# A change to a kernel

A Trainium2 kernel in raw Bass. Each change is traced through the code before it is run; then its result is given, and at the end why.

## The inputs

From the reference program:

~~~python
D_MODEL = 2048
BATCH = 1
SEQ = 256
DEPTH = 1
CONV_CH = 1024
CONV_K = 31
N_HEADS = 8
QK_NOPE = 128
QK_ROPE = 64
V_HEAD = 128
QK_HEAD = QK_NOPE + QK_ROPE
Q_LORA = 768
KV_LORA = 512
ATTN_CH = N_HEADS * V_HEAD
MIX_WIDTH = CONV_CH + ATTN_CH
IN_COLS = 2 * CONV_CH + Q_LORA + KV_LORA + QK_ROPE
ROPE_THETA = 10000.0
Q_BLOCK = 128
D_FF = ((8 * D_MODEL // 3 + 255) // 256) * 256
EPS = 1e-6
MIX_WIDTH_2 = D_MODEL
HEAD_DIM = 128
ATTN_WIDTH = MIX_WIDTH_2 // 2
ATTN_HEADS = ATTN_WIDTH // HEAD_DIM
KV_HEADS = 2
GQA_GROUP = ATTN_HEADS // KV_HEADS
WINDOW = 128
ATTN_BLOCK = 128
GLA_WIDTH = MIX_WIDTH_2 - ATTN_WIDTH
GLA_HEADS = 4
GLA_KEY_WIDTH = GLA_WIDTH // 2
GLA_DK = GLA_KEY_WIDTH // GLA_HEADS
GLA_DV = GLA_WIDTH // GLA_HEADS
GLA_DECAY_RANK = 16
GLA_GATE_NORMALIZER = 16.0
GLA_CHUNK = 64
D_FF_2 = 5632
CONV_WIDTH = 3
NORM_EPS = 1e-6
IN_TOTAL = sum(IN_WIDTHS)
_drawn_inputs = setup_inputs
def setup_inputs(seed=0):
    out = dict(first_inputs(seed))
    for name, value in second_inputs(seed + 1).items():
        if name != "x":
            out[name + "_2"] = value
    return out
def setup_inputs(seed=0):
    import zlib
    import numpy as np
    out = dict(_drawn_inputs(seed))
    spreads = {}
    factors = {'conv_ln_b': 3.958,
     'norm1_g_2': 5.277,
     'attn_q_norm_g_2': 8.0,
     'attn_k_norm_g_2': 8.0,
     'attn_sink_2': 8.0,
     'gla_ba_fwd_2': 7.547,
     'gla_ba_bwd_2': 7.451,
     'gla_out_norm_g_2': 8.0,
     'norm2_g_2': 5.915,
     'conv_b_2': 6.333}
    for name, (base, spread) in spreads.items():
        noise = np.random.default_rng([zlib.crc32(name.encode()), seed]).standard_normal(out[name].shape)
        drawn = base * np.exp(spread * noise) if base else spread * noise
        out[name] = __import__('jax').numpy.asarray(drawn.astype(out[name].dtype))
    for name, factor in factors.items():
        out[name] = (out[name] * factor).astype(out[name].dtype)
    return out
~~~

## The kernel

This version passes the check below. Parts that the changes do not touch are left out, as marked.

~~~python
from contextlib import ExitStack
import numpy as np
import concourse.bass as bass
from concourse import mybir
F32 = mybir.dt.float32
F32R = mybir.dt.float32r
I32 = mybir.dt.int32
ALU = mybir.AluOpType
ACT = mybir.ActivationFunctionType
X = mybir.AxisListType.X
P = 128
SEQ = 256
TOK = SEQ // P
DM = 2048
KD = DM // P
NB = 512
EPS = 1e-6
RING = 4
MASKED = -3.0e38
CONV = 1024
CC = CONV // P
TAPS = 31
HEADS = 8
NOPE, ROPE, VD = 128, 64, 128
QKH = NOPE + ROPE
QL, KVL = 768, 512
QC, KVC = QL // P, KVL // P
Z1 = QL + KVL + ROPE
# ... lines 29 to 32 left out
HD = 128
KVH = 2
GH, DK, DV, RANK, CHUNK = 4, 128, 256, 16, 64
# ... lines 36 to 41 left out
def _phase(blocks, tiles, width):
    start = len(SHAPES)
    SHAPES.extend([(kc, width(b)) for b in range(blocks) for kc in tiles])
    return start
IN1_COLS = [(0, 512), (1024, 512), (512, 512), (1536, 512), (2048, 448), (2496, 448), (2944, 448)]
# ... lines 47 to 53 stand in the diff
T_IN2 = _phase(10, [2] * 8, lambda b: W2)
T_OUT2 = _phase(4, [2] * 8, lambda b: NB)
# ... lines 56 to 62 stand in the diff
F_XT3 = F_FF1 + 2 * FB
F_MIX2, F_XT4 = F_XT3 + 8, F_XT3 + 16
GAINS = [("pre_mix_norm", KD), ("q_norm", QC), ("kv_norm", KVC), ("conv_b", CC), ("conv_ln_g", CC),
         ("conv_ln_b", CC), ("conv_out_norm", CC), ("attn_out_norm", CC), ("pre_ffn_norm", KD),
         ("norm1_g_2", KD), ("norm2_g_2", KD)]
G_AT, _n = {}, 0
for _name, _k in GAINS:
    G_AT[_name] = _n
    _n += _k
G_ROWS = _n
def build(nc, a, out):
    ctx = ExitStack()
    with ctx:
        def sb(name, shape, dt=F32):
            return ctx.enter_context(nc.sbuf_tensor(name, shape, dt))
        def overlay(tensors, stay=False):
            inner = ExitStack()
            got = [inner.enter_context(nc.sbuf_tensor(n, s, d)) for n, s, d in tensors]
            if stay:
                ctx.push(inner)
            else:
                inner.close()
            return got
        def sem(name):
            return ctx.enter_context(nc.semaphore(name))
        x_sb = sb("x_sb", [P, TOK, DM])
        raw = sb("raw", [P, RING, 2, NB])
# ... lines 90 to 92 left out
        ones = sb("ones", [P, P])
        gains = sb("gains", [P, G_ROWS])
        convw = sb("convw", [P, TAPS * CC])
# ... lines 96 to 105 left out
        ms = sb("ms", [P, 64])
        rstd = sb("rstd", [P, 64])
# ... lines 108 to 112 left out
        y_dn, _, grow_dn = overlay([("y_dn", [P, TOK * DM], F32), ("under_grow", [P, DM], F32), ("grow_dn", [P, DM], F32)])
# ... lines 114 to 117 left out
        hT_hi = sb("hT_hi", [P, KD, SEQ], F32R)
        hT_lo = sb("hT_lo", [P, KD, SEQ], F32R)
        z1, uT, cv, q1, kv1, attn1, qkT, qpeT, att1_s, att1_p, kpe, kpeT = overlay([
            ("z1", [P, TOK, Z1], F32), ("uT", [P, CC, SEQ + TAPS - 1], F32), ("cv", [P, CC, SEQ], F32),
            ("q1", [P, TOK, HEADS * QKH], F32), ("kv1", [P, TOK, DM], F32), ("attn1", [P, TOK, CONV], F32),
            ("qkT", [P, 2, 2, SEQ], F32), ("qpeT", [ROPE, 2, SEQ], F32), ("att1_s", [P, 2, 3 * P], F32),
            ("att1_p", [P, 2, 3 * P], F32), ("kpe", [P, TOK, ROPE], F32), ("kpeT", [ROPE, SEQ], F32)])
        taken = sum([TOK * Z1, CC * (SEQ + TAPS - 1), CC * SEQ, TOK * HEADS * QKH, TOK * DM, TOK * CONV,
                     4 * SEQ, 2 * SEQ, 6 * P, 6 * P, TOK * ROPE, SEQ])
# ... lines 127 to 133 stand in the diff
            ("gqk", [P, 2, HD], F32), ("gla_g", [P, DV], F32)])
        taken = TOK * Z2 + 8 * NB + 2 * GH * SEQ + 6 * GH * SEQ
        _, lrT, wa2 = overlay([("under_lr", [P, taken], F32), ("lrT", [RANK + 1, 2, SEQ], F32),
                               ("wa2", [RANK + 1, 2, NB], F32)])
        rows, = overlay([("rows", [P, 8, P], F32)])
        trig_t, = overlay([("under_trig", [P, 8 * P], F32), ("trig_t", [P, 4, TOK * 96], F32)])[1:]
# ... lines 140 to 142 left out
        ps = ctx.enter_context(nc.psum_tensor("ps", [P, 8, NB], F32))
# ... lines 144 to 149 left out
        raw_landed = [sem(f"raw_landed{s}") for s in range(RING)]
        hi_ready, lo_ready, tile_used = sem("hi_ready"), sem("lo_ready"), sem("tile_used")
        gemm_free = [sem("gemm_free0"), sem("gemm_free1")]
        tp_ready, tp_hi, tp_free = sem("tp_ready"), sem("tp_hi"), sem("tp_free")
        x_landed, params_landed, late_landed, grow_landed, out_landed = (
            sem("x_landed"), sem("params_landed"), sem("late_landed"), sem("grow_landed"), sem("out_landed"))
        rows_landed = sem("rows_landed")
        ident_ready, consts_ready, masks_ready = sem("ident_ready"), sem("consts_ready"), sem("masks_ready")
        rows_T, gains_ready = sem("rows_T"), sem("gains_ready")
# ... lines 159 to 173 stand in the diff
            sem("aT_hi_ready"), sem("aT_ready"), sem("conv2_step"))
        gl_mm, gl_act, gl_dve = sem("gl_mm"), sem("gl_act"), sem("gl_dve")
        fac_exp, fac_ready = sem("fac_exp"), sem("fac_ready")
        g_AT, g_at, g_KT, g_kt, g_SS, g_st, g_O, g_o = (
            sem("g_AT"), sem("g_at"), sem("g_KT"), sem("g_kt"), sem("g_SS"), sem("g_st"), sem("g_O"), sem("g_o"))
        mix2_ready, gate2_ready = sem("mix2_ready"), sem("gate2_ready")
        def chunks(w):
            return w[0].rearrange("(c p) n -> p c n", p=P)
        w_in, w_uq, w_ukv, w_out = chunks(a["w_in"]), chunks(a["w_uq"]), chunks(a["w_ukv"]), chunks(a["w_out"])
# ... lines 183 to 187 left out
        def cols(n, w=NB):
            return bass.ts(n, w)
        def in_sbuf(eng, B, base=0):
            eng.wait_ge(gemm_free[B % 2], base + B // 2 + 1)
        def last_of(b, d):
            return b.rearrange("p h (c s) -> p (h c) s", s=CHUNK)[:, :, CHUNK - 1 if d == 0 else 0]
        def gla_sum(d, c):
            bank, i = {(0, 0): (2, 0), (0, 2): (2, 1), (1, 2): (3, 0), (0, 1): (4, 0), (1, 3): (4, 1), (1, 1): (6, 0)}[d, c]
# ... lines 196 to 198 left out
        ss4 = ss[:, 56:64]
        block = ctx.enter_context(nc.Block())
        @block.sync
        def _(sp):
            for t in range(TOK):
                sp.dma_start(x_sb[:, t, :], a["x"][0, t * P:(t + 1) * P, :]).then_inc(x_landed, 16)
            def load(c0, step, w, k0, at):
                kc, width = SHAPES[c0]
                s = c0 % RING
                if c0 >= RING:
                    sp.wait_ge(lo_ready, c0 - RING + 1 + step)
                sp.dma_start(raw[:, s, :kc, :width], w[:, k0:k0 + kc, at]).then_inc(raw_landed[s], 16)
# ... lines 211 to 215 left out
            def rows_phase(c0, w, tiles):
                T = len(tiles)
                load_block(c0, 0, w, tiles, cols(0))
                with sp.Fori(1, 4) as n:
                    load_block(c0, n * T, w, tiles, cols(n))
            for b, (n0, width) in enumerate(IN1_COLS):
                load_block(T_IN1 + 8 * b, 0, w_in, [2] * 8, slice(n0, n0 + width))
            for b in range(3):
# ... lines 224 to 230 stand in the diff
            with sp.Fori(0, FB) as j:
                ff1(j)
            rows_phase(T_DN1, w_down, DN_TILES)
            for b, n in enumerate(B2_ORDER):
                load_block(T_IN2 + 8 * b, 0, w_in2, [2] * 8, slice(n * W2, (n + 1) * W2))
            rows_phase(T_OUT2, w_out2, [2] * 8)
            with sp.Fori(0, FB) as j:
# ... lines 238 to 240 left out
            for n in range(4):
                sp.wait_ge(row_y, 9 + n)
# ... lines 243 to 245 left out
        R = {}
        at = 0
# ... lines 248 to 252 left out
        def r_count(name):
            return R_ORDER.index(name) + 1
        def r_of(tensor, name, lo=0, n=None):
            at, k = R[name]
            return tensor[:, at + lo:at + lo + (k - lo if n is None else n)]
        @block.gpsimd
        def _(pool):
            count = [0]
            def step(ins):
                count[0] += 1
                ins.then_inc(pool_step, 1)
                pool.wait_ge(pool_step, count[0])
# ... lines 265 to 269 left out
            for at, sign in ((0, 1), (2 * P, 1), (3 * P, -1)):
                step(pool.affine_select(out=masks[:, at:at + P], in_=masks[:, at:at + P], compare_op=ALU.is_ge,
                                        fill=MASKED, base=0, pattern=[[-sign, P]], channel_multiplier=sign))
            for d, (m, c) in enumerate([(-1, 1), (1, -1)]):
                step(pool.affine_select(out=tri[:, d, :], in_=tri[:, d, :], compare_op=ALU.is_ge, fill=0.0,
                                        base=0, pattern=[[c, P]], channel_multiplier=m))
                step(pool.affine_select(out=tri[:, d, 0:CHUNK], in_=tri[:, d, 0:CHUNK], compare_op=ALU.is_ge,
                                        fill=0.0, base=CHUNK - 1, pattern=[[0, CHUNK]], channel_multiplier=-1))
                step(pool.affine_select(out=tri[:, d, CHUNK:P], in_=tri[:, d, CHUNK:P], compare_op=ALU.is_ge,
                                        fill=0.0, base=-CHUNK, pattern=[[0, CHUNK]], channel_multiplier=1))
            step(pool.tensor_copy(gmask[:], tri[:]))
            step(pool.affine_select(out=gmask[:, 1, :], in_=gmask[:, 1, :], compare_op=ALU.is_gt, fill=0.0,
# ... lines 282 to 293 stand in the diff
                kc, width = SHAPES[c0]
                s = c0 % RING
                pe.wait_ge(lo_ready, c0 + 1 + step)
                for k in range(kc):
                    for t in range(TOK):
                        o = banks(t, width)
                        first, last = start and k == 0, stop and k == kc - 1
                        xh, xl = A[0][:, k0 + k, t * P:(t + 1) * P], A[1][:, k0 + k, t * P:(t + 1) * P]
                        wh, wl = w_hi[:, s, k, :width], w_lo[:, s, k, :width]
                        pe.matmul(o, xh, wh, start=first, stop=False)
                        pe.matmul(o, xh, wl, start=False, stop=False)
                        mm = pe.matmul(o, xl, wh, start=False, stop=last)
                mm.then_inc(tile_used, 1)
            def pair(p):
                return lambda t, width: ps[:, 2 * p + t, :width]
            H = (hT_hi, hT_lo)
            def fill(F, src, n, wait=None):
                if F >= 4:
                    pe.wait_ge(tp_free, F - 3)
                for k in range(2):
                    for t in range(TOK):
                        mm = pe.transpose(ps[:, 4 + F % 4, k * SEQ + t * P:k * SEQ + (t + 1) * P],
                                          src[:, t, (2 * n + k) * P:(2 * n + k + 1) * P], ident[:])
                mm.then_inc(tp_ready, 1)
            def with_fills(c0, F, src, ready, banks):
# ... lines 319 to 321 left out
                for n in range(8):
                    pe.wait_ge(tp_free, F + n + 1)
# ... lines 324 to 382 left out
            def up_tiles(first, lo, hi):
                for g in range(lo, hi):
                    b, n = divmod(g, 3)
                    B = 7 + b
# ... lines 387 to 395 left out
            for b in range(4):
                B = 10 + b
# ... lines 398 to 440 left out
            def attn1_PV(h):
# ... lines 442 to 447 left out
                pe.matmul(ps[:, b + 3, VD:2 * VD], pT[2], v[1], start=False, stop=True).then_inc(at_PV, 1)
# ... lines 449 to 451 left out
            for h in range(HEADS + 1):
                if h + 1 < HEADS:
                    attn1_T(h + 1)
                if h < HEADS:
                    attn1_S(h)
# ... lines 457 to 485 stand in the diff
                    gemm_tile(c0 + n, step, A, k0, banks, n == 0, n == len(tiles) - 1)
                    k0 += tiles[n]
            def rows_rest(c0, A, tiles):
# ... lines 489 to 498 stand in the diff
                for n in range(lo, hi):
                    gemm_tile(c0 + n, step, H, 2 * n, pair(p), n == 0, n == 7)
            def ff1_turn(j):
                pe.wait_ge(gemm_free[1], G_FF1 + 1 + j)
                for f in range(2):
                    pe.wait_ge(tp_free, F_FF1 + f - 1 + 2 * j)
# ... lines 505 to 512 left out
            with pe.Fori(1, FB) as j:
                pe.wait_ge(gemm_free[0], G_FF1 + j)
# ... lines 515 to 517 left out
                pe.wait_ge(gemm_free[1], G_FF1 + j)
                ff_tiles(T_FF1 + 8, 16 * j, 1, 0, 8)
            A = (aT_hi, aT_lo)
            pe.wait_ge(gemm_free[0], G_FF1 + FB)
# ... lines 522 to 524 left out
            pe.wait_ge(tp_free, F_XT3)
# ... lines 526 to 552 left out
            for d in range(2):
                for h in range(GH):
                    for t in range(TOK):
                        at = h * SEQ + t * P
# ... lines 557 to 564 left out
            for i, c0 in enumerate((QG, KG)):
                for h in range(GH):
                    for t in range(TOK):
                        at = h * SEQ + t * P
# ... lines 569 to 700 left out
            with pe.Fori(1, FB) as j:
                pe.wait_ge(gemm_free[0], G_FF2 + j)
# ... lines 703 to 706 left out
                pe.wait_ge(gemm_free[1], G_FF2 + j)
# ... lines 708 to 711 left out
            pe.wait_ge(gemm_free[0], G_FF2 + FB)
# ... lines 713 to 720 left out
        def _(act):
            done = [0]
            def split_hi(c0, step):
# ... lines 724 to 726 left out
                if c0 >= RING:
                    act.wait_ge(tile_used, c0 - RING + 1 + step)
                act.activation(w_hi[:, s, :kc, :width], raw[:, s, :kc, :width], ACT.Copy).then_inc(hi_ready, 1)
            def hi_upto(n):
                for g in range(done[0], n):
                    split_hi(g, 0)
                done[0] = n
            def hi_tiles(c0, step, lo, hi):
                for g in range(c0 + lo, c0 + hi):
                    split_hi(g, step)
            count = [0]
            def step(ins):
                count[0] += 1
                ins.then_inc(act_step, 1)
                act.wait_ge(act_step, count[0])
            def fill_hi(F, dst, k, gain=None, bank=None):
                act.wait_ge(tp_ready, F + 1)
                b = 4 + F % 4
                for i in range(2):
                    at = G_AT[gain[0]] + gain[1] + i if gain else None
                    ins = act.activation(dst[:, k + i, :], ps[:, b, i * SEQ:(i + 1) * SEQ], ACT.Copy,
                                         **({"scale": gains[:, at:at + 1]} if gain else {}))
                ins.then_inc(tp_hi, 1)
# ... lines 750 to 755 left out
            taps = a["conv_w"][0].rearrange("k (c p) -> (k c) p", p=P)
            act.dma_start(rows[:, 1, :], taps[0:P, :]).then_inc(params_landed, 16)
            act.dma_start(rows[0:TAPS * CC - P, 2, :], taps[P:TAPS * CC, :]).then_inc(params_landed, 16)
# ... lines 759 to 762 left out
            act.dma_start(invf[:], a["inv_freq"].to_broadcast([P, 96])).then_inc(params_landed, 16)
# ... lines 764 to 766 left out
            act.dma_start(sinkb[:], a["attn_sink_2"].to_broadcast([P, HEADS])).then_inc(params_landed, 16)
# ... lines 768 to 783 left out
            def scaled(B, gend, dst, name, at, width, func=ACT.Copy, free=True):
                act.wait_ge(tile_used, gend)
                for t in range(TOK):
                    ins = act.activation(dst(t), ps[:, 2 * (B % 2) + t, :width], func, scale=r_of(rstd, name, at + t, 1))
                ins.then_inc(gemm_free[B % 2], 1)
# ... lines 789 to 813 left out
            def z1_block(b):
                act.wait_ge(tile_used, T_IN1 + 8 * (b + 5))
                for t in range(TOK):
                    ins = act.activation(z1[:, t, b * 448:(b + 1) * 448], ps[:, 2 * (b % 2) + t, :448], ACT.Copy,
                                         scale=r_of(rstd, "x0", t, 1))
# ... lines 819 to 853 left out
            def attn_exp(h, h0, src, scale):
                e = h % 2
                act.wait_ge(at_max, h0 + h + 1)
                for t in range(TOK):
                    ins = act.activation(src(e, t), src(e, t), ACT.Exp, bias=amax[:, e, t, 2:3], scale=scale,
                                         accum_out=asum[:, e, 0, t:t + 1])
# ... lines 860 to 867 left out
            for h in range(HEADS + 1):
                if h + 1 < HEADS:
                    attn1_qk(h + 1)
                if h >= 1:
                    attn_pT(h - 1, 0, lambda e: att1_p[:, e, :], 3)
# ... lines 873 to 918 stand in the diff
                    ins = squares(junk(t), x_sb[:, t, :], name, t)
                ins.then_inc(sq_done, 1)
            def with_fills(c0, F, gain):
                hi_upto(c0 + 4)
                for n in range(4):
                    fill_hi(F + n, hT_hi, 2 * n, (gain, 2 * n))
# ... lines 925 to 929 left out
            act.wait_ge(rstd_ready, r_count("x1"))
            def silu1(j):
                act.wait_ge(tile_used, T_FF1 + 8 + 16 * j)
                for t in range(TOK):
                    ins = act.activation(gate_s[:, t, :], ps[:, t, :], ACT.Silu, scale=r_of(rstd, "x1", t, 1))
                ins.then_inc(gemm_free[0], 1)
            def turn_hi(j):
                for f in range(2):
                    act.wait_ge(tp_ready, F_FF1 + f + 1 + 2 * j)
                    act.activation(aT_hi_flat[:, bass.ts(2 * j + f, 2 * SEQ)], ps[:, 4 + f, :], ACT.Copy).then_inc(tp_hi, 1)
# ... lines 940 to 943 left out
            with act.Fori(1, FB) as j:
# ... lines 945 to 947 left out
                act.wait_ge(gemm_free[1], G_FF1 + j)
                silu1(j)
                hi_tiles(T_FF1, 16 * j, 11, 16)
            done[0] = T_DN1
            hi_upto(T_DN1 + 7)
            turn_hi(FB - 1)
            act.dma_start(grow_dn[:], a["post_ffn_norm"].to_broadcast([P, DM])).then_inc(grow_landed, 16)
            hi_upto(T_DN1 + 24)
# ... lines 956 to 966 stand in the diff
            act.dma_start(gla_g[:], a["gla_out_norm_g_2"].to_broadcast([P, DV])).then_inc(late_landed, 16)
            for d, name in enumerate(("fwd", "bwd")):
                act.dma_start(wa2[0:RANK, d, :], a[f"gla_wa2_{name}_2"][0]).then_inc(late_landed, 16)
                act.dma_start(wa2[RANK:RANK + 1, d, :], a[f"gla_ba_{name}_2"]).then_inc(late_landed, 16)
            with_fills(T_IN2, F_XT3, "norm1_g_2")
            x_squares(4, lambda t: fac[:, t].rearrange("p a h s -> p (a h s)")[:, 0:DM], "x2")
            act.wait_ge(rstd_ready, r_count("x2"))
            def z2_block(p):
                n = B2_ORDER[p]
                act.wait_ge(tile_used, T_IN2 + 8 * (p + 1))
                for t in range(TOK):
                    ins = act.activation(z2[:, t, n * W2:(n + 1) * W2], ps[:, 2 * (p % 2) + t, :W2], ACT.Copy,
                                         scale=r_of(rstd, "x2", t, 1))
                ins.then_inc(gemm_free[p % 2], 1)
# ... lines 981 to 995 left out
            act.activation(gb[:, 0], gb[:, 0], ACT.Ln, bias=1.0).then_inc(gl_act, 1)
# ... lines 997 to 1009 left out
            for i in range(2):
                act.activation(qT2[:, 2 * i:2 * i + 2, :], ps[:, 4 + i, :].rearrange("p (h s) -> p h s", h=2), ACT.Copy,
                               scale=float(DK) ** -0.5)
# ... lines 1013 to 1072 left out
            for n in range(8):
                F = F_MIX2 + n
# ... lines 1075 to 1140 left out
        def _(dve):
            done = [0]
# ... lines 1143 to 1146 left out
                dve.wait_ge(hi_ready, c0 + 1 + step)
                dve.tensor_tensor(w_lo[:, s, :kc, :width], raw[:, s, :kc, :width],
                                  w_hi[:, s, :kc, :width].bitcast(F32), ALU.subtract).then_inc(lo_ready, 1)
            def lo_upto(n):
                for g in range(done[0], n):
                    split_lo(g, 0)
                done[0] = n
            def lo_tiles(c0, step, lo, hi):
                for g in range(c0 + lo, c0 + hi):
                    split_lo(g, step)
            def step(ins):
                count[0] += 1
                ins.then_inc(dve_step, 1)
                dve.wait_ge(dve_step, count[0])
            def fill_lo(F, hi, lo, k, gain=None):
                dve.wait_ge(tp_hi, F + 1)
                b = 4 + F % 4
                for i in range(2):
                    src = ps[:, b, i * SEQ:(i + 1) * SEQ]
                    h = hi[:, k + i, :].bitcast(F32)
                    if gain:
                        at = G_AT[gain[0]] + gain[1] + i
                        ins = dve.scalar_tensor_tensor(out=lo[:, k + i, :], in0=src, scalar=gains[:, at:at + 1],
                                                       in1=h, op0=ALU.mult, op1=ALU.subtract)
                    else:
                        ins = dve.tensor_tensor(lo[:, k + i, :], src, h, ALU.subtract)
                ins.then_inc(tp_free, 1)
            def mean_sq(name, width, src=None):
                dve.tensor_scalar(r_of(ms, name), r_of(ss, name) if src is None else src, 1.0 / width, EPS, ALU.mult,
                                  ALU.add).then_inc(ms_ready, 1)
            dve.memset(ones[:], 1.0).then_inc(consts_ready, 1)
            dve.memset(minus_half[:], -0.5).then_inc(consts_ready, 1)
            step(dve.memset(uT[:, :, 0:TAPS - 1], 0.0))
            for n in range(4):
                if n == 0:
                    dve.wait_ge(gains_ready, 1)
# ... lines 1183 to 1198 left out
            dve.wait_ge(gains_ready, 3)
# ... lines 1200 to 1214 left out
            def gate_u(g):
                dve.wait_ge(gemm_free[1], g + 1)
                dve.tensor_tensor(a_s, a_s, sg_s, ALU.mult).then_inc(u_ready, 1)
            gate_u(0)
            lo_upto(23)
            dve.wait_ge(trig_abs, 1)
            dve.tensor_scalar(tt[2], tt[1], -1.0, float(np.pi / 2), ALU.mult, ALU.add).then_inc(trig_arg, 1)
            tap = [0]
# ... lines 1223 to 1234 stand in the diff
                    if j == 0:
# ... lines 1236 to 1258 stand in the diff
            dve.tensor_scalar(ms[:, at:at + 2], ss[:, at:at + 2], 1.0 / QL, EPS, ALU.mult, ALU.add)
            dve.tensor_scalar(ms[:, at + 2:at + 4], ss[:, at + 2:at + 4], 1.0 / KVL, EPS, ALU.mult,
                              ALU.add).then_inc(ms_ready, 1)
            lo_upto(62)
            for n in range(2):
# ... lines 1264 to 1270 stand in the diff
                t1, t2 = tmp
                dve.tensor_tensor(t1, x1, cos, ALU.mult)
                step(dve.tensor_tensor(t2, x2, sin, ALU.mult))
                dve.tensor_tensor(dst[:, :, :, 0:half], t1, t2, ALU.subtract)
                step(dve.tensor_tensor(dst[:, :, :, half:2 * half], x2, cos, ALU.mult))
                step(dve.tensor_tensor(t1, x1, sin, ALU.mult))
                dve.tensor_tensor(dst[:, :, :, half:2 * half], dst[:, :, :, half:2 * half], t1, ALU.add).then_inc(sem_done, 1)
# ... lines 1278 to 1298 left out
            def attn_out(h, h0, dst):
                b, e = 4 * (h % 2), h % 2
                dve.wait_ge(at_PV, h0 + h + 1)
# ... lines 1302 to 1304 left out
            for h in range(HEADS + 1):
                if h < HEADS:
                    attn1_max(h)
                if h >= 1:
                    e = (h - 1) % 2
                    dve.wait_ge(at_exp, h)
                    step(dve.reciprocal(asum[:, e, 1, :], asum[:, e, 0, :]))
                    taps(4)
                    attn_out(h - 1, 0, lambda t: attn1[:, t, (h - 1) * VD:h * VD])
# ... lines 1314 to 1353 stand in the diff
                    ins = dve.scalar_tensor_tensor(out=y[:, bass.ts(2 * n + t, NB)], in0=ps_flat[:, bass.ts(2 * n + t, NB)],
# ... lines 1355 to 1363 stand in the diff
                    for t in range(TOK):
                        ins = dve.scalar_tensor_tensor(out=x_sb[:, t, cols(n)], in0=y[:, bass.ts(2 * n + t, NB)],
                                                       scalar=r_of(rstd, name, t, 1), in1=x_sb[:, t, cols(n)],
                                                       op0=ALU.mult, op1=ALU.add)
                    ins.then_inc(x_new, 1)
            def with_fills(c0, F, gain):
                for n in range(4):
                    fill_lo(F + n, hT_hi, hT_lo, 2 * n, (gain, 2 * n))
                    lo_upto(c0 + n + 1)
# ... lines 1373 to 1388 stand in the diff
            lo_upto(T_FF1 + 16)
            dve.wait_ge(rstd_ready, r_count("x1"))
            def product(j):
                dve.wait_ge(gemm_free[0], G_FF1 + 1 + j)
                dve.wait_ge(tile_used, T_FF1 + 16 + 16 * j)
                for t in range(TOK):
                    ins = dve.scalar_tensor_tensor(out=prod_s[:, t, :], in0=ps[:, 2 + t, :], scalar=r_of(rstd, "x1", t, 1),
                                                   in1=gate_s[:, t, :], op0=ALU.mult, op1=ALU.mult)
                ins.then_inc(gemm_free[1], 1)
            aT_hi_flat = aT_hi[:].rearrange("p c s -> p (c s)")
            aT_lo_flat = aT_lo[:].rearrange("p c s -> p (c s)")
            def turn_lo(j):
                for f in range(2):
                    dve.wait_ge(tp_hi, F_FF1 + f + 1 + 2 * j)
                    dve.tensor_tensor(aT_lo_flat[:, bass.ts(2 * j + f, 2 * SEQ)], ps[:, 4 + f, :],
                                      aT_hi_flat[:, bass.ts(2 * j + f, 2 * SEQ)].bitcast(F32),
                                      ALU.subtract).then_inc(tp_free, 1)
# ... lines 1406 to 1417 left out
            dve.wait_ge(grow_landed, 32)
# ... lines 1419 to 1540 left out
            for n in range(8):
                F = F_MIX2 + n
# ... lines 1543 to 1633 left out
~~~

## The check

Each version is built for the chip and then run in the instruction-level simulator with its race detector on. The run must end, and the outputs must be finite and agree with the reference within bounds. A version can fail by a data race, a semaphore race, a deadlock, NaN or inf, wrong values, a read of memory that it has not written, or a refusal by the build. The simulator fills memory that was never written with NaN and refuses most reads of bytes that still belong to an earlier tile.

## Change 1, to the kernel above

~~~diff
--- before.py
+++ after.py
@@ -47,7 +47,7 @@
 T_IN1 = _phase(7, [2] * 8, lambda b: IN1_COLS[b][1])
 T_UQ = _phase(3, [2] * 3, lambda b: NB)
 T_UKV = _phase(4, [2] * 2, lambda b: NB)
-T_OUT1 = _phase(4, [2] * 8, lambda b: NB)
+T_OUT1 = _phase(8, [2] * 4, lambda b: NB)
 T_FF1 = _phase(2 * FB, [2] * 8, lambda b: NB)
 DN_TILES = [2] * 20 + [1] * 4
 T_DN1 = _phase(4, DN_TILES, lambda b: NB)
@@ -56,7 +56,7 @@
 T_FF2 = _phase(2 * FB, [2] * 8, lambda b: NB)
 T_DN2 = _phase(4, DN_TILES, lambda b: NB)
 T_END = len(SHAPES)
-G_FF1 = 7
+G_FF1 = 9
 G_IN2 = G_FF1 + FB
 G_FF2 = G_IN2 + 5
 F_XT1, F_LAT, F_MIX1, F_XT2, F_FF1 = 0, 8, 13, 17, 25
@@ -127,7 +127,12 @@
         _, latT_hi, latT_lo = overlay([("under_lat", [P, taken], F32),
                                        ("latT_hi", [P, QC + KVC, SEQ], F32R), ("latT_lo", [P, QC + KVC, SEQ], F32R)])
         _, lnsq = overlay([("under_ln", [P, taken], F32), ("lnsq", [P, CC, SEQ], F32)])
-        y_out, grow_out = overlay([("y_out", [P, TOK * DM], F32), ("grow_out", [P, DM], F32)])
+        taken += 2 * (QC + KVC) * SEQ
+        _, tap_prod = overlay([("under_tap", [P, taken], F32), ("tap_prod", [P, 2, SEQ], F32)])
+        taken = TOK * Z1 + CC * (SEQ + TAPS - 1) + CC * SEQ
+        _, grow_out = overlay([("under_gout", [P, taken], F32), ("grow_out", [P, DM], F32)])
+        taken += TOK * HEADS * QKH
+        _, y_out = overlay([("under_y", [P, taken], F32), ("y_out", [P, TOK * DM], F32)])
         z2, gb, qT2, kT2, fac, kaT, gqk, gla_g = overlay([
             ("z2", [P, TOK, Z2], F32), ("gb", [P, 2, 2, 2 * NB], F32), ("qT2", [P, GH, SEQ], F32),
             ("kT2", [P, GH, SEQ], F32), ("fac", [P, 2, 4, GH, SEQ], F32), ("kaT", [P, KVH, SEQ], F32),
@@ -159,15 +164,14 @@
         dve_step, act_step, pool_step = sem("dve_step"), sem("act_step"), sem("pool_step")
         ms_ready, rstd_ready, sq_done = sem("ms_ready"), sem("rstd_ready"), sem("sq_done")
         u_ready, cu_ready, cu_free = sem("u_ready"), sem("cu_ready"), sem("cu_free")
-        a_ready = sem("a_ready")
-        conv_tap = sem("conv_tap")
+        conv_tap, pool_mul, pool_add = sem("conv_tap"), sem("pool_mul"), sem("pool_add")
         trig_arg, trig_abs, trig_done = sem("trig_arg"), sem("trig_abs"), sem("trig_done")
         at_T, at_qk, at_S, at_max, at_exp, at_PT, at_pT, at_PV, at_out = (
             sem("at_T"), sem("at_qk"), sem("at_S"), sem("at_max"), sem("at_exp"), sem("at_PT"), sem("at_pT"),
             sem("at_PV"), sem("at_out"))
         rope_ready, kpe_ready = sem("rope_ready"), sem("kpe_ready")
         ln_mm, ln_dve, ln_act = sem("ln_mm"), sem("ln_dve"), sem("ln_act")
-        attn_scaled, mix_conv = sem("attn_scaled"), sem("mix_conv")
+        mix_conv, conv_hi, y_ready = sem("mix_conv"), sem("conv_hi"), sem("y_ready")
         row_sq, row_y, x_new = sem("row_sq"), sem("row_y"), sem("x_new")
         ct_ready, ct_center, ct_free, cg_silu, prod_ready, aT_hi_ready, aT_ready, conv2_step = (
             sem("ct_ready"), sem("ct_center"), sem("ct_free"), sem("cg_silu"), sem("prod_ready"),
@@ -224,7 +228,10 @@
                 load_block(T_UQ + 3 * b, 0, w_uq, [2] * 3, cols(b))
             for b in range(4):
                 load_block(T_UKV + 2 * b, 0, w_ukv, [2] * 2, cols(b))
-            rows_phase(T_OUT1, w_out, [2] * 8)
+            for half in range(2):
+                for n in range(4):
+                    for i in range(4):
+                        load(T_OUT1 + 16 * half + 4 * n + i, 0, w_out, CC * (1 - half) + 2 * i, cols(n))
             def ff1(j):
                 load_block(T_FF1, 16 * j, w_gate, [2] * 8, cols(j))
                 load_block(T_FF1 + 8, 16 * j, w_up, [2] * 8, cols(j))
@@ -282,12 +289,31 @@
                                     base=0, pattern=[[-1, P]], channel_multiplier=1))
             pool.iota(posf[:, 1, :], pattern=[[P, TOK]], base=0, channel_multiplier=1,
                       allow_small_or_imprecise_dtypes=True).then_inc(masks_ready, 1)
+            def conv_pair(g):
+                c, base = 4 * g + 2, (TAPS - 1) * g
+                acc = cv[:, c:c + 2, :]
+                def tap(out, j):
+                    w = convw[:, bass.ds(j * CC + c, 2)].unsqueeze(2).to_broadcast([P, 2, SEQ])
+                    return pool.tensor_tensor(out, uT[:, c:c + 2, bass.ds(j, SEQ)], w, ALU.mult)
+                pool.wait_ge(gains_ready, 3)
+                pool.wait_ge(cu_free, 2 * g + 2)
+                step(tap(acc, 0))
+                at = G_AT["conv_b"] + c
+                bias = gains[:, at:at + 2].unsqueeze(2).to_broadcast([P, 2, SEQ])
+                step(pool.tensor_tensor(acc, acc, bias, ALU.add))
+                with pool.Fori(1, TAPS) as j:
+                    tap(tap_prod[:], j).then_inc(pool_mul, 1)
+                    pool.wait_ge(pool_mul, base + j)
+                    pool.tensor_tensor(acc, acc, tap_prod[:], ALU.add).then_inc(pool_add, 1)
+                    pool.wait_ge(pool_add, base + j)
             pool.wait_ge(consts_ready, 2)
             for n, name in enumerate(R_ORDER):
                 pool.wait_ge(ms_ready, n + 1)
                 k = R[name][1]
                 pool.tensor_tensor(r_of(rstd, name), r_of(ms, name), minus_half[:, 0:k],
                                    ALU.pow).then_inc(rstd_ready, 1)
+                if name in ("x0", "lat"):
+                    conv_pair(0 if name == "x0" else 1)
         @block.tensor
         def _(pe):
             def gemm_tile(c0, step, A, k0, banks, start, stop):
@@ -457,29 +483,45 @@
                 if h >= 1:
                     attn_PT(h - 1, 0, 3, src1)
                     attn1_PV(h - 1)
-            pe.wait_ge(conv_tap, TAPS * CC)
             pe.wait_ge(at_out, HEADS)
-            for c in range(CC):
-                mm = pe.matmul(ps[:, 0, 0:SEQ], ones[:], cv[:, c, :], start=(c == 0), stop=(c == CC - 1))
-            mm.then_inc(ln_mm, 1)
-            def column_sums(bank, done):
+            for n in range(4):
+                fill(F_MIX1 + n, attn1, n)
+            def column_sums(bank):
                 for t in range(TOK):
                     for c in range(CC):
                         mm = pe.matmul(ps[:, bank, t:t + 1], lnsq[:, c, t * P:(t + 1) * P], ones[:, 0:1],
                                        start=(c == 0), stop=(c == CC - 1))
-                mm.then_inc(done, 1)
-            pe.wait_ge(ln_act, 1)
-            column_sums(1, ln_mm)
-            pe.wait_ge(ln_dve, 2)
-            for t in range(TOK):
-                mm = pe.matmul(ps[:, 0, t * P:(t + 1) * P], ones[:], lnsq[:, 0, t * P:(t + 1) * P],
-                               start=True, stop=True)
-            mm.then_inc(ln_mm, 1)
-            pe.wait_ge(ln_act, 3)
-            column_sums(1, ln_mm)
-            pe.wait_ge(attn_scaled, 1)
-            for n in range(4):
-                fill(F_MIX1 + n, attn1, n)
+                mm.then_inc(ln_mm, 1)
+            for g in range(32):
+                half, b, i = g // 16, g // 4, g % 4
+                if g == 2:
+                    pe.wait_ge(conv_tap, TAPS * CC // 2)
+                    pe.wait_ge(pool_add, 2 * (TAPS - 1))
+                    pe.wait_ge(tp_free, F_MIX1 + 4)
+                    for c in range(CC):
+                        mm = pe.matmul(ps[:, 4, 0:SEQ], ones[:], cv[:, c, :], start=(c == 0), stop=(c == CC - 1))
+                    mm.then_inc(ln_mm, 1)
+                if g == 6:
+                    pe.wait_ge(ln_act, 1)
+                    column_sums(5)
+                if g == 8:
+                    pe.wait_ge(ln_dve, 2)
+                    for t in range(TOK):
+                        mm = pe.matmul(ps[:, 4, t * P:(t + 1) * P], ones[:], lnsq[:, 0, t * P:(t + 1) * P],
+                                       start=True, stop=True)
+                    mm.then_inc(ln_mm, 1)
+                if g == 14:
+                    pe.wait_ge(ln_act, 3)
+                    column_sums(5)
+                if i == 0 and b < 6:
+                    pe.wait_ge(gemm_free[b % 2], 7 + b // 2)
+                if i == 0 and b >= 6:
+                    pe.wait_ge(y_ready, b - 5)
+                if g < 4:
+                    pe.wait_ge(tp_free, F_MIX1 + i + 1)
+                if 16 <= g < 20:
+                    pe.wait_ge(mix_conv, i + 1)
+                gemm_tile(T_OUT1 + g, 0, H, CC * (1 - half) + 2 * i, pair(b % 2), i == 0, i == 3)
             def rows_tiles(c0, step, A, tiles, lo, hi, banks):
                 k0 = sum(tiles[:lo])
                 for n in range(lo, hi):
@@ -489,10 +531,6 @@
                 T = len(tiles)
                 with pe.Fori(1, 4) as n:
                     rows_tiles(c0, n * T, A, tiles, 0, T, lambda t, width: ps_flat[:, bass.ts(2 * n + t, NB)])
-            pe.wait_ge(tp_free, F_MIX1 + 4)
-            pe.wait_ge(mix_conv, 1)
-            rows_tiles(T_OUT1, 0, H, [2] * 8, 0, 8, pair(0))
-            rows_rest(T_OUT1, H, [2] * 8)
             def x_ready(base):
                 return lambda n: pe.wait_ge(x_new, base + n // 2 + 1)
             def ff_tiles(c0, step, p, lo, hi):
@@ -873,46 +911,56 @@
                 if h < HEADS:
                     attn_exp(h, 0, s1, float(QKH) ** -0.5)
             act.wait_ge(at_out, HEADS)
+            act.dma_start(grow_out[:], a["post_mix_norm"].to_broadcast([P, DM])).then_inc(grow_landed, 16)
             for t in range(TOK):
                 ins = squares(kv1[:, t, 0:CONV], attn1[:, t, :], "attn", t)
             ins.then_inc(sq_done, 1)
+            for n in range(4):
+                fill_hi(F_MIX1 + n, hT_hi, CC + 2 * n, ("attn_out_norm", 2 * n))
+            hi_upto(T_OUT1 + 5)
+            def attn_half(n):
+                scaled(14 + n, T_OUT1 + 4 * (n + 1), lambda t: y_out[:, (2 * n + t) * NB:(2 * n + t + 1) * NB], "attn",
+                       0, NB)
             act.wait_ge(ln_dve, 1)
             act.activation(lnsq[:], cv[:], ACT.Square).then_inc(ln_act, 1)
+            act.wait_ge(rstd_ready, r_count("attn"))
+            hi_upto(T_OUT1 + 8)
+            attn_half(0)
+            hi_upto(T_OUT1 + 11)
             act.wait_ge(ln_dve, 3)
             for c in range(CC):
                 g, b = G_AT["conv_ln_g"] + c, G_AT["conv_ln_b"] + c
                 ins = act.activation(cv[:, c, :], cv[:, c, :], ACT.Silu, scale=gains[:, g:g + 1], bias=gains[:, b:b + 1])
             ins.then_inc(ln_act, 1)
+            attn_half(1)
+            hi_upto(T_OUT1 + 13)
             act.wait_ge(ln_act, 2)
             act.activation(lnsq[:], cv[:], ACT.Square).then_inc(ln_act, 1)
             for c in range(CC):
                 g = G_AT["conv_out_norm"] + c
                 ins = act.activation(hT_hi[:, c, :], cv[:, c, :], ACT.Copy, scale=gains[:, g:g + 1])
-            ins.then_inc(ln_act, 1)
+                if c % 2 == 1:
+                    ins.then_inc(conv_hi, 1)
+            hi_upto(T_OUT1 + 16)
+            attn_half(2)
+            hi_upto(T_OUT1 + 19)
+            attn_half(3)
+            def y_squares(n):
+                act.wait_ge(y_ready, n + 1)
+                for t in range(TOK):
+                    ins = act.activation(lnsq[:].rearrange("p c s -> p (c s)")[:, bass.ts(2 * (n % 2) + t, NB)],
+                                         y_out[:, (2 * n + t) * NB:(2 * n + t + 1) * NB], ACT.Square,
+                                         accum_out=ss4[:, 4 * t + n:4 * t + n + 1])
+                ins.then_inc(row_sq, 1)
             for n in range(4):
-                fill_hi(F_MIX1 + n, hT_hi, CC + 2 * n, ("attn_out_norm", 2 * n))
-            act.wait_ge(mix_conv, 1)
-            act.wait_ge(at_PV, HEADS)
-            act.wait_ge(tp_free, F_MIX1 + 4)
-            act.dma_start(grow_out[:], a["post_mix_norm"].to_broadcast([P, DM])).then_inc(grow_landed, 16)
-            def row_squares(c_end, step, n, y, name, scale):
+                hi_upto(T_OUT1 + 16 + 4 * n + 7)
+                y_squares(n)
+            def row_squares(c_end, step, n, y):
                 act.wait_ge(tile_used, c_end + step)
                 for t in range(TOK):
-                    at = R[name][0]
                     ins = act.activation(y[:, bass.ts(2 * n + t, NB)], ps_flat[:, bass.ts(2 * n + t, NB)], ACT.Square,
-                                         accum_out=ss4[:, bass.ts(4 * t + n, 1)],
-                                         **({"scale": r_of(rstd, scale, t, 1)} if scale else {}))
+                                         accum_out=ss4[:, bass.ts(4 * t + n, 1)])
                 ins.then_inc(row_sq, 1)
-            act.wait_ge(rstd_ready, r_count("conv"))
-            hi_upto(T_OUT1 + 8)
-            c0, T = T_OUT1, 8
-            with act.Fori(1, 4) as n:
-                hi_tiles(c0, n * T, 0, 3)
-                row_squares(c0, n * T, n - 1, y_out, "out1", "conv")
-                hi_tiles(c0, n * T, 3, T)
-            done[0] = T_FF1
-            hi_upto(T_FF1 + 3)
-            row_squares(T_FF1, 0, 3, y_out, "out1", "conv")
             def x_squares(base, junk, name):
                 act.wait_ge(x_new, base + 4)
                 for t in range(TOK):
@@ -956,11 +1004,11 @@
             c0, T = T_DN1, 24
             with act.Fori(1, 4) as n:
                 hi_tiles(c0, n * T, 0, 3)
-                row_squares(c0, n * T, n - 1, y_dn, "dn1", None)
+                row_squares(c0, n * T, n - 1, y_dn)
                 hi_tiles(c0, n * T, 3, T)
             done[0] = T_IN2
             hi_upto(T_IN2 + 3)
-            row_squares(T_IN2, 0, 3, y_dn, "dn1", None)
+            row_squares(T_IN2, 0, 3, y_dn)
             act.wait_ge(row_y, 8)
             for i, name in enumerate(("attn_q_norm_g_2", "attn_k_norm_g_2")):
                 act.dma_start(gqk[:, i, :], a[name].to_broadcast([P, HD])).then_inc(late_landed, 16)
@@ -1223,12 +1271,12 @@
             def taps(n):
                 for _ in range(n):
                     i = tap[0]
-                    if i == TAPS * CC:
+                    if i == TAPS * CC // 2:
                         return
-                    g, r = divmod(i, 4 * TAPS)
-                    j, c = divmod(r, 4)
+                    g, r = divmod(i, 2 * TAPS)
+                    j, c = divmod(r, 2)
                     c += 4 * g
-                    if j == 0 and c == 4 * g:
+                    if r == 0:
                         dve.wait_ge(cu_free, 2 * g + 2)
                     w = convw[:, j * CC + c:j * CC + c + 1]
                     u = uT[:, c, j:j + SEQ]
@@ -1236,23 +1284,23 @@
                         b = G_AT["conv_b"] + c
                         ins = dve.tensor_scalar(cv[:, c, :], u, w, gains[:, b:b + 1], ALU.mult, ALU.add)
                     else:
-                        dve.wait_ge(conv_tap, i - 3)
+                        dve.wait_ge(conv_tap, i - 1)
                         ins = dve.scalar_tensor_tensor(out=cv[:, c, :], in0=u, scalar=w, in1=cv[:, c, :],
                                                        op0=ALU.mult, op1=ALU.add)
                     ins.then_inc(conv_tap, 1)
                     tap[0] += 1
             for g in range(24, 36):
                 lo_upto(g)
-                taps(4)
+                taps(3)
             gate_u(1)
             for g in range(36, 56):
                 lo_upto(g)
-                taps(4)
+                taps(3)
             for n in range(3):
                 fill_lo(F_LAT + n, latT_hi, latT_lo, 2 * n, ("q_norm", 2 * n))
             for g in range(56, 60):
                 lo_upto(g)
-                taps(4)
+                taps(3)
             lo_upto(60)
             dve.wait_ge(sq_done, 2)
             at = R["lat"][0]
@@ -1264,7 +1312,7 @@
                 fill_lo(F_LAT + 3 + n, latT_hi, latT_lo, QC + 2 * n, ("kv_norm", 2 * n))
             for g in range(63, 71):
                 lo_upto(g)
-                taps(4)
+                taps(3)
             def rope(dst, src, half, heads, at, tmp, sem_done):
                 x1, x2 = src[:, :, :, 0:half], src[:, :, :, half:2 * half]
                 cos, sin = (trig[:, :, i, at:at + half].unsqueeze(2).to_broadcast([P, TOK, heads, half]) for i in range(2))
@@ -1314,40 +1362,58 @@
             dve.wait_ge(sq_done, 3)
             mean_sq("attn", CONV)
             taps(TAPS * CC)
+            for n in range(4):
+                fill_lo(F_MIX1 + n, hT_hi, hT_lo, CC + 2 * n, ("attn_out_norm", 2 * n))
+            lo_upto(T_OUT1 + 5)
             dve.wait_ge(ln_mm, 1)
-            dve.wait_ge(conv_tap, TAPS * CC)
-            sums = ps[:, 0, 0:SEQ].unsqueeze(1).to_broadcast([P, CC, SEQ])
+            dve.wait_ge(conv_tap, TAPS * CC // 2)
+            sums = ps[:, 4, 0:SEQ].unsqueeze(1).to_broadcast([P, CC, SEQ])
             dve.scalar_tensor_tensor(out=cv[:], in0=sums, scalar=-1.0 / CONV, in1=cv[:], op0=ALU.mult,
                                      op1=ALU.add).then_inc(ln_dve, 1)
-            dve.wait_ge(rstd_ready, r_count("attn"))
-            for t in range(TOK):
-                ins = dve.tensor_scalar(attn1[:, t, :], attn1[:, t, :], r_of(rstd, "attn", t, 1), None, ALU.mult)
-            step(ins)
+            lo_upto(T_OUT1 + 8)
             dve.wait_ge(ln_mm, 2)
-            mean_sq("ln", CONV, ps[:, 1, 0:TOK])
+            mean_sq("ln", CONV, ps[:, 5, 0:TOK])
             dve.wait_ge(rstd_ready, r_count("ln"))
             for t in range(TOK):
                 ins = dve.tensor_scalar(lnsq[:, 0, t * P:(t + 1) * P], ident[:], r_of(rstd, "ln", t, 1), None, ALU.mult)
             ins.then_inc(ln_dve, 1)
+            lo_upto(T_OUT1 + 9)
             dve.wait_ge(ln_mm, 3)
-            spread = ps[:, 0, 0:SEQ].unsqueeze(1).to_broadcast([P, CC, SEQ])
+            spread = ps[:, 4, 0:SEQ].unsqueeze(1).to_broadcast([P, CC, SEQ])
             dve.tensor_tensor(cv[:], spread, cv[:], ALU.mult).then_inc(ln_dve, 1)
-            dve.wait_ge(ln_mm, 4)
-            mean_sq("conv", CONV, ps[:, 1, 0:TOK])
-            dve.wait_ge(rstd_ready, r_count("conv"))
-            step(dve.reciprocal(r_of(ms, "attn"), r_of(rstd, "conv")))
-            for t in range(TOK):
-                ins = dve.tensor_scalar(attn1[:, t, :], attn1[:, t, :], ms[:, R["attn"][0] + t:R["attn"][0] + t + 1],
-                                        None, ALU.mult)
-            ins.then_inc(attn_scaled, 1)
-            dve.wait_ge(ln_act, 4)
+            lo_upto(T_OUT1 + 13)
             for c in range(CC):
                 g = G_AT["conv_out_norm"] + c
+                if c % 2 == 0:
+                    dve.wait_ge(conv_hi, c // 2 + 1)
                 ins = dve.scalar_tensor_tensor(out=hT_lo[:, c, :], in0=cv[:, c, :], scalar=gains[:, g:g + 1],
                                                in1=hT_hi[:, c, :].bitcast(F32), op0=ALU.mult, op1=ALU.subtract)
-            ins.then_inc(mix_conv, 1)
+                if c % 2 == 1:
+                    ins.then_inc(mix_conv, 1)
+            lo_upto(T_OUT1 + 15)
+            dve.wait_ge(ln_mm, 4)
+            mean_sq("conv", CONV, ps[:, 5, 0:TOK])
+            lo_upto(T_OUT1 + 19)
+            dve.wait_ge(rstd_ready, r_count("conv"))
+            def conv_half(n):
+                dve.wait_ge(tile_used, T_OUT1 + 16 + 4 * (n + 1))
+                in_sbuf(dve, 14 + n)
+                for t in range(TOK):
+                    y = y_out[:, (2 * n + t) * NB:(2 * n + t + 1) * NB]
+                    ins = dve.scalar_tensor_tensor(out=y, in0=ps[:, 2 * (n % 2) + t, :], scalar=r_of(rstd, "conv", t, 1),
+                                                   in1=y, op0=ALU.mult, op1=ALU.add)
+                ins.then_inc(y_ready, 1)
+            def times_gain(n):
+                dve.wait_ge(row_sq, n + 1)
+                y = y_out[:, 2 * n * NB:(2 * n + 2) * NB].rearrange("p (t n) -> p t n", t=TOK)
+                dve.tensor_tensor(y, y, grow_out[:, cols(n)].unsqueeze(1).to_broadcast([P, TOK, NB]),
+                                  ALU.mult).then_inc(row_y, 1)
+            dve.wait_ge(grow_landed, 16)
             for n in range(4):
-                fill_lo(F_MIX1 + n, hT_hi, hT_lo, CC + 2 * n, ("attn_out_norm", 2 * n))
+                lo_upto(T_OUT1 + 16 + 4 * n + 6)
+                conv_half(n)
+                if n > 0:
+                    times_gain(n - 1)
             def row_scale(base, n, y, grow, scale):
                 dve.wait_ge(row_sq, base + 1 + n)
                 for t in range(TOK):
@@ -1355,9 +1421,14 @@
                                                    scalar=r_of(rstd, scale, t, 1) if scale else 1.0,
                                                    in1=grow[:, cols(n)], op0=ALU.mult, op1=ALU.mult)
                 ins.then_inc(row_y, 1)
-            def new_x(name, y, c_next):
+            def new_x(name, y, c_next, between=None):
+                if between:
+                    dve.wait_ge(row_sq, 4)
                 step(dve.tensor_reduce(r_of(ss, name), ss4.rearrange("p (t n) -> p t n", t=TOK), X, ALU.add))
                 mean_sq(name, DM)
+                if between:
+                    between()
+                    dve.wait_ge(row_y, 4)
                 lo_upto(c_next + 1)
                 dve.wait_ge(rstd_ready, r_count(name))
                 for n in range(4):
@@ -1373,16 +1444,7 @@
                 for n in range(4, 8):
                     fill_lo(F + n, hT_hi, hT_lo, 2 * n, (gain, 2 * n))
                     lo_upto(c0 + n + 1)
-            lo_upto(T_OUT1 + 8)
-            dve.wait_ge(grow_landed, 16)
-            with dve.Fori(1, 4) as n:
-                lo_tiles(T_OUT1, 8 * n, 0, 3)
-                row_scale(0, n - 1, y_out, grow_out, "conv")
-                lo_tiles(T_OUT1, 8 * n, 3, 8)
-            done[0] = T_FF1
-            row_scale(0, 3, y_out, grow_out, "conv")
-            dve.wait_ge(row_y, 4)
-            new_x("out1", y_out, T_FF1)
+            new_x("out1", y_out, T_FF1, lambda: times_gain(3))
             with_fills(T_FF1, F_XT2, "pre_ffn_norm")
             dve.wait_ge(sq_done, 4)
             mean_sq("x1", DM)
~~~

### Trace

1. Hunks in order.
 - `T_OUT1` becomes 8 blocks of 4 tiles; `G_FF1` goes from 7 to 9.
 - Overlays: `tap_prod` after `latT_lo`; `grow_out` after `cv`; `y_out` after `q1`.
 - Semaphores: `pool_mul`, `pool_add`, `conv_hi`, `y_ready` added; `a_ready`, `attn_scaled` removed.
 - SP loads `w_out` in two K halves.
 - Pool runs `conv_pair` after `x0` and after `lat`.
 - PE: fills of `attn1` first, then 32 tiles in pairs 0/1 with layer-norm sums in banks 4/5.
 - ACT: `attn_half`, `conv_hi`, `y_squares`; `row_squares` loses two arguments.
 - DVE: half of the taps, new `lo_upto` positions, `conv_half`, `times_gain`, `new_x(between)`.

2. Counts. 8·4 = 32 tiles, as 4·8 before, so later `T_` constants do not move. T_OUT1 = 56+9+8 = 73 = T. Blocks B = 0..13 gave each `gemm_free` 7 increments; `attn_half` uses B = 14..17, two more each: 9, which is `G_FF1`. `conv_half(n)` waits through `in_sbuf(dve, 14 + n)` for 8, 8, 9, 9, matching attn_half(0..3).

3. Weights. Half 0 loads k0 = 8, 10, 12, 14, and PE uses `CC * (1 - half) + 2 * i`, the same; half 1 uses 0..6. `hT` chunks 8..15 come from attention and 0..7 from conv, so the pairing holds.

4. Overlays in elements: z1 0..2688, uT to 4976, cv to 7024, q1 to 10096, kv1 to 14192, attn1 after it. `grow_out` is 7024..9072, inside q1; `y_out` is 10096..14192, exactly kv1. Does the grow DMA hit a live q1? ACT issues it after `at_out` ≥ HEADS, which follows every head's transposes and PV. kv1 is dead then too, except for the ACT junk of `squares(kv1...)`; `attn_half(0)` follows `rstd_ready` for attn, which follows `sq_done` 3. Ordered. `tap_prod` lies at 24816..25328, past latT, so PE's latent reads do not meet it. The overlays' own extent grows 2 KiB; the full SBUF total cannot be formed because allocations are left out.

5. Pool conv. g=0 covers channels 2,3; g=1 covers 6,7. DVE's `divmod(i, 2 * TAPS)` covers 0,1 and 4,5. DVE count 2·31·2 = 124 = `TAPS * CC // 2`. Pool loop j = 1: mul raises `pool_mul` to base+1, is waited for, then the add raises `pool_add`, waited for. j=15: base+15. j=30: base+30; g=1 has base 30 and ends at 60 = `2 * (TAPS - 1)`. Each overwrite of `tap_prod` follows a waited add. Tap 0 and the bias go through `step`.

6. Are Pool's inputs written? It waits `gains_ready` 3 and `cu_free` 2g+2, the same values DVE uses for the same group. The uT margin is set by a DVE memset under `step`, before `gate_u` raises `u_ready`; the transposes behind `cu_free` come after. Operands are all SBUF, legal for GpSimd, since the Trainium skill's PSUM page bars it only from PSUM. DVE's tap wait of i-1 covers tap i-2, the previous one on the same channel.

7. Can Pool's placement block the reciprocal roots? conv_pair(0) needs only group-0 u, which needs x0, already served. conv_pair(1) comes after lat and needs the first four input blocks. Neither waits on a later rstd, so there is no cycle.

8. PSUM. Fills 13..16 use banks 5, 6, 7, 4; PE waits `tp_free` 17 before bank 4. Attention banks are free after `at_out`. Pair reuse: b=2 and 3 wait 8, b=4 and 5 wait 9, b=6 waits `y_ready` 1 and b=7 waits 2, each the reader of block b-2. Bank 4 is rewritten after `ln_dve` 2, bank 5 after `ln_act` 3, which follows the "ln" read. FF1's first matmuls are behind fills that wait for `x_new`, after all `y_ready`.

9. Deadlock across the ring of 4: hi of tile g waits `tile_used` g-3.
 - ACT to T+5 needs tile 0 only. PE does g=0,1, then the sums at g=2; DVE at T+5 takes `ln_mm` 1 and raises `ln_dve` 1.
 - ACT squares and goes to T+8 (needs 4 tiles); DVE to T+8; PE meets `ln_act` 1 at g=6.
 - DVE raises `ln_dve` 2 for g=8 and has lo T+9; `ln_mm` 3 gives `ln_dve` 3. attn_half(0) has freed pair 0.
 - ACT to T+13 needs 10 tiles: hi T+12 waits T+10, so PE g=9, which needs lo T+10. DVE's run to T+13 provides it from hi T+10, already made. Closed.
 - `conv_hi` 1..4, `mix_conv` 1..4, lo T+15; g=14 finds `ln_act` 3, and `ln_mm` 4 frees DVE.
 - ACT to T+19 needs 16 tiles, PE g=15 needs lo T+16, which DVE's T+19 run gives.
 - Tail, n=0: lo T+22 against hi T+23, conv_half(0) at tile T+20. n=3: lo T+34, hi T+35, last wait T+32, and g=31 needs only lo T+32. It drains.

10. `lnsq`: column sums finish (`ln_mm` 2) before DVE writes chunk 0; the second Square follows `ln_dve` 3; y_squares' junk follows `y_ready` 1, after rstd "conv", after `ln_mm` 4. Junk slot reuse at n=2 follows `y_ready` 3, issued after times_gain(0) waited `row_sq` 1. `cv`'s first centring follows `ln_mm` 1, which carries both conv semaphores.

11. Does the gain spoil the squares? `times_gain(n)` waits `row_sq` n+1. `new_x` waits `row_sq` 4 before reducing, then runs times_gain(3) and waits `row_y` 4. Totals of 4 stay, so the later `row_y` 8 holds. Arithmetic: y = attn·r_attn + conv·r_conv, then gain and rstd of out1, the same as the earlier ratio form.

12. Signatures: both printed `row_squares` calls lose their extra arguments, and both `column_sums` calls use one. Other callers, if any, are in left-out lines.

13. Nothing found fails. The riskiest new access is `y_out` over kv1 while the attention half streams in, closed by `act.wait_ge(at_out, HEADS)` and the `rstd_ready` wait. A pass is forecast, with unseen SBUF space as the residual doubt.

Verdict before the run: it passes the check (chance of passing: 85 in 100).

### Result

The version failed with a data race.

~~~text
RaceCondition: Single-core race (core 0)
READ(raw) without proper synchronization with prior op WRITE(raw) that updates raw_landed2 to 448, but this READ only waited on raw_landed2 >= 432. The prior op is SDMA packets on HWDGE queue of SP (qSPDynamicHW) engines 0,1,2,3,4,5,6,7,8,9,10,11,12,13,14,15 (#112 on engine 0).
Prior Instruction I-314 :  SP DMACopy out=[dt.float32@raw_set+2048:[[4096, 128], [512, 2], [1, 512]], R64[SP_bcreg0_lo:SP_bcreg0_hi]] in=[dt.float32@in_w_gate_set:R[SP_tmp_312][[5632, 128], [720896, 2], [1, 512]], R64[SP_bcreg0_lo:SP_bcreg0_hi]] queue=qSPDynamicHW mode=Copy oob_is_err=True cce_op=AluOpType.bypass single_packet=False ant_dge_precooked=True  update:S[raw_landed2]+=16
Current Instruction I-10217 : DVE TensorTensor wait:S[hi_ready]>=107 out=[dt.float32r@w_lo_set+2048:[[4096, 128], [1, 1024]]] in=[dt.float32@raw_set+2048:[[4096, 128], [1, 1024]], dt.float32@w_hi_set+2048:[[4096, 128], [1, 1024]]] op=AluOpType.subtract  update:S[lo_ready]++1
Prior Instruction Traceback:
  File 
~~~

## Trying a fix

The race message, whose traceback is cut, has a DVE subtract with `hi_ready` >= 107, so tile 106, slot 2. Its landing count is 27·16 = 432; 448 is the SP load of tile 110, which waits for `lo_ready` 107, the first split of 106. So DVE splits 106 twice. With T_OUT1 = 73 and T_FF1 = 105, the new `lo_upto(T_OUT1 + 16 + 4 * n + 6)` reaches 107 at n = 3. Then `new_x` calls `lo_upto(106)`: an empty range, yet `done[0] = n` moves the mark back. In `with_fills`, `lo_upto(107)` splits 106 again and puts `lo_ready` one too high. The mark must never fall. Skipping only `new_x`'s call leaves `with_fills`' own `lo_upto(106)` to lower it, so the helper is the place; `hi_upto` has the same slip.

~~~diff
--- before.py
+++ after.py
@@ -769,5 +769,5 @@
                 for g in range(done[0], n):
                     split_hi(g, 0)
-                done[0] = n
+                done[0] = max(done[0], n)
             def hi_tiles(c0, step, lo, hi):
                 for g in range(c0 + lo, c0 + hi):
@@ -1199,5 +1199,5 @@
                 for g in range(done[0], n):
                     split_lo(g, 0)
-                done[0] = n
+                done[0] = max(done[0], n)
             def lo_tiles(c0, step, lo, hi):
                 for g in range(c0 + lo, c0 + hi):
~~~

The mark stays at 107 through `new_x` and the first two fills, and tile 107 is split next, once. `lo_ready` again equals the number of tiles split, so the load of tile 110 follows the only read of 106. ACT's mark rises from 108 to 109, so its order is unchanged. No semaphore or space is added. The doubt is a later fault hidden by the early stop, perhaps in an overlay or a left-out line. Chance of passing: 86 in 100.

The patched version passed the check.

The pass bears out the double split and shows no later fault in the simulator; the patched version was not run on a chip. The `lo_upto` hunk cures it, with no overlap given up and no order added. The `hi_upto` hunk, never tested alone, only guards: no printed ACT target falls. The forecast's "the only read of 106" is wrong: ACT's `split_hi` reads that raw slot too, before DVE does.

## Why change 1 failed

The deciding rule comes from the code: each tile is split once, and `lo_ready` counts those splits. Before the change `done[0] = T_FF1` stood ahead of `new_x`, so its target was a step forward.

A chip would be harmed too (not run): tile 106's `w_lo` can be rebuilt from tile 110's raw data and tile 106's `w_hi`, and the surplus `lo_ready` increment makes later waits pass one tile early.

The trace in hindsight. Step 9 went wrong. It worked out "lo T+34" and closed with "It drains", without noticing that T+34 passes `T_FF1` = T+32, and without following the counter into `new_x`. Step 11 did visit `new_x`, but only for `row_sq` and `row_y`; no step read `lo_upto(c_next + 1)` beside `done[0] = n`. All of these lines were printed.

Step 9 also miscounted against its own formula. Running `hi_upto` to T+13 ends with tile T+12, which waits for `tile_used` T+9, nine tiles and not ten; to T+19 needs fifteen, not sixteen. Those slips hide no deadlock: the patched version ran to the end.

To carry over. When a change lets a build-time progress counter run ahead into the next phase, list every target in call order across the phase boundary and check that none is lower than the one before, where the helper assigns the target unconditionally.
